# A change to a kernel

A Trainium2 kernel in Tile. Each change is traced through the code before it is run; then its result is given, and at the end why.

## The inputs

From the reference program:

~~~python
D_MODEL = 1024
BATCH = 1
SEQ = 1024
DEPTH = 1
HEAD_DIM = 64
W_FOX = (D_MODEL * 3 // 8) // HEAD_DIM * HEAD_DIM
N_HEADS_FOX = W_FOX // HEAD_DIM
CONV_CH = D_MODEL // 4
W_DIL = D_MODEL - W_FOX - CONV_CH
N_HEADS_DIL = W_DIL // HEAD_DIM
DILATION_PAIRS = ((128, 1), (512, 4), (2048, 16))
CONV_K = 31
FFN_CONV_K = 3
D_FF = ((8 * D_MODEL // 3 + 127) // 128) * 128
Q_BLOCK = 128
EPS = 1e-6
OFF_QA = 0
OFF_KA = OFF_QA + W_FOX
OFF_VA = OFF_KA + W_FOX
OFF_FA = OFF_VA + W_FOX
OFF_QB = OFF_FA + N_HEADS_FOX
OFF_KB = OFF_QB + W_DIL
OFF_VB = OFF_KB + W_DIL
OFF_GV = OFF_VB + W_DIL
OFF_GG = OFF_GV + CONV_CH
N_IN = OFF_GG + CONV_CH
kernel_name = 'hybrid_fox_dilated_conformer_convffn'
_first_inputs = setup_inputs
_narrow_inputs = setup_inputs
~~~

The reference program's inputs, by name, type and shape:

~~~text
x: float32 [1, 1024, 1024]
ln1_g: float32 [1, 1024]
w_in: float32 [1, 1024, 2822]
b_forget: float32 [1, 6]
g_out_fox: float32 [1, 384]
g_out_dil: float32 [1, 384]
conv_w: float32 [1, 31, 256]
conv_b: float32 [1, 256]
cnorm_g: float32 [1, 256]
cnorm_b: float32 [1, 256]
w_o: float32 [1, 1024, 1024]
ln2_g: float32 [1, 1024]
w_up: float32 [1, 1024, 5632]
ffn_conv_w: float32 [1, 3, 5632]
ffn_conv_b: float32 [1, 5632]
w_down: float32 [1, 2816, 1024]
g_final: float32 [1024]
~~~

## The kernel

This version passes the check below. Parts that the changes do not touch are left out, as marked.

~~~python
from itertools import chain
from contextlib import ExitStack, nullcontext
import concourse.bass as bass
import concourse.tile as tile
from concourse import mybir
from concourse._compat import with_exitstack
F32 = mybir.dt.float32
F32R = mybir.dt.float32r
BF16 = mybir.dt.bfloat16
AF = mybir.ActivationFunctionType
ALU = mybir.AluOpType
PSUM = bass.MemoryType.PSUM
P = 128
S = 1024
D = 1024
DT = D // P
NT = S // P
HALF = 512
NFOX = 6
NPAIR = 3
DFF = 2816
NFF = DFF // P
EPS = 1e-6
BIG = 1e30
WS = (2, 2, 0.6, 2, 0.6, 2, 0.6, 2)
WT = (1.4, 1.0, 1.8, 1.4, 1.4, 1.4, 2.2, 0.2)
TOTAL = sum(WS) + sum((n // 2 + 1) * w for n, w in enumerate(WT))
AHEAD = (3, 1, 1), 2
F1 = (9, 12, 14, 18, 21, 23, 27, 30)
F3 = (2, 4, 6, 14, 1, 6, 10)
FE = (0, 6, 6, 5)
ORD = (1, 6, 7, 5, 4, 2, 3)
UORD = (1, 6, 5, 3, 2, 7, 4)
PARTS = ((0, 1, 2), (3, 4, 5), (6, 7, 8))
NPR = sum(len(g) for g in PARTS)
LAST = 2 * NPR
NL = NFF - LAST
C_LN1, C_LN2, C_GF, C_GFOX, C_GDIL = 0, 8, 16, 24, 27
C_CB, C_CNG, C_CNB, C_CW = 30, 32, 34, 36
C_FW = C_CW + 62
C_FB = C_FW + 3 * 44
C_BF = C_FB + 44
N_PAR = C_BF + NFOX
@with_exitstack
def hybrid_trunk(ctx: ExitStack, tc: tile.TileContext, xT, par, win, wvf, wo, wup, wdn,
                 tri, ident, dtab, outT):
    nc = tc.nc
    V, A, G, T = nc.vector, nc.scalar, nc.gpsimd, nc.tensor
    cp = ctx.enter_context(tc.tile_pool(name="cp", bufs=1))
    wp = ctx.enter_context(tc.tile_pool(name="wp", bufs=4))
    ap_ = ctx.enter_context(tc.tile_pool(name="ap", bufs=16))
    dram = ctx.enter_context(tc.tile_pool(name="dram", bufs=1, space=bass.MemoryType.DRAM))
    A.preload_act_table_set("natural_log_exp_and_others")
    prm = cp.tile([P, N_PAR], F32, name="prm")
    onf = cp.tile([P, P], F32, name="onf")
    V.memset(onf, 1.0)
    epst = cp.tile([P, 1], F32, name="epst")
    V.memset(epst, EPS)
    def ln_exp_set():
        tc.keep_in_program_order(A.preload_act_table_set("natural_log_exp_and_others"))
    def col(c):
        return prm[:, c:c + 1]
    def act_tile(name, dt=F32R):
        return ap_.tile([P, S], dt, tag="act", name=name, bufs=16)
    def pair_tile(name, shape=None, dt=F32R):
        return ap_.tile(shape or [P, S], dt, tag="pair", name=name, bufs=8)
    def load_w(src, kt, name, hi_eng=None):
        with tc.high_priority():
            raw = wp.tile([P, 4, P], F32, tag="raw", name=f"raw_{name}", bufs=2)
            nc.sync.dma_start(raw[:, 0:kt, :], src)
            hi = wp.tile([P, 4, P], F32R, tag="wh", name=f"wh_{name}", bufs=3)
            lo = wp.tile([P, 4, P], F32R, tag="wl", name=f"wl_{name}", bufs=3)
# ... lines 73 to 80 left out
    def load_chunk(src, kt, name, **kw):
        w = []
        for k0 in range(0, kt, 4):
            n = min(4, kt - k0)
            w += load_w(src[:, k0:k0 + n, :], n, f"{name}_{k0}", **kw)
        return w
    def mm3(ps, w, x, sl, first, last, **kw):
        wh, wl = w
        xh, xl = x
        T.matmul(ps, lhsT=wh, rhs=xh[:, sl], start=first, stop=False, **kw)
        T.matmul(ps, lhsT=wh, rhs=xl[:, sl], start=False, stop=False, **kw)
        T.matmul(ps, lhsT=wl, rhs=xh[:, sl], start=False, stop=last, **kw)
    def mm_gen(ps, ws, xs, sl):
        n = len(ws)
        for i in range(n):
            mm3(ps, ws[i], xs[i], sl, i == 0, i == n - 1)
            yield
    def drain(gen):
        for _ in gen:
            pass
    def mm_all(ps, ws, xs, sl):
        drain(mm_gen(ps, ws, xs, sl))
    def colsum(ps, *srcs):
        for n, o in enumerate(srcs):
            T.matmul(ps, lhsT=onf, rhs=o, start=n == 0, stop=n == len(srcs) - 1)
    def rsqrt(out, ps, n_mean, v, t):
        A.activation(t, ps, AF.Ln, scale=1.0 / n_mean, bias=epst)
        V.tensor_scalar(v, ps, -0.5 / n_mean, -0.5 * EPS, op0=ALU.mult, op1=ALU.add)
        A.activation(out, t, AF.Exp, scale=-0.5)
        V.tensor_mul(t, out, out)
        V.tensor_mul(t, t, v)
        V.scalar_tensor_tensor(out, t, 1.5, out, op0=ALU.add, op1=ALU.mult)
    HS = [slice(0, HALF), slice(HALF, S)]
    xh_ = [[], []]
    def X(e, i, sl=slice(0, HALF)):
        return xh_[i][e // 2][:, e % 2, sl]
    YORD = (6, 7, 0, 1, 2, 3, 4, 5)
    with ExitStack() as cb_:
        bp = cb_.enter_context(tc.tile_pool(name="bp", bufs=1))
        g1c = bp.tile([P, DT], F32, name="g1c")
        A.dma_start(g1c, par[:, C_LN1:C_LN1 + DT])
        A.dma_start(prm, par)
        idf = bp.tile([P, P], F32, name="idf")
        A.dma_start(idf, ident)
        trf = bp.tile([P, P], F32, tag="tr", name="trf", bufs=1)
        A.dma_start(trf, tri)
        idb = [bp.tile([P, P], BF16, name=f"idb{r}") for r in range(2)]
        mkb = [bp.tile([P, P], BF16, name=f"mkb{r}") for r in range(2)]
        ps1 = cb_.enter_context(tc.tile_pool(name="ps1", bufs=2, space=PSUM))
        def sp_tile(name, shape=None, dt=F32):
            return bp.tile(shape or [P, S], dt, tag="sp", name=name, bufs=6)
        def y_tile(name):
            return bp.tile([P, S], F32, tag="y", name=name, bufs=4)
        def mm_ps(name):
            return ps1.tile([P, HALF], F32, tag="mm", name=name, bufs=2)
        def s_ps(name):
            return ps1.tile([P, HALF], F32, tag="sc", name=name, bufs=5)
        def pt_ps(name):
            return ps1.tile([P, HALF], F32, tag="sc", name=name, bufs=5)
        def half_rsqrt(out, ps, n_mean, name):
            v = bp.tile([P, HALF], F32, tag="ph", name=f"{name}v", bufs=2)
            t = bp.tile([P, HALF], F32, tag="pl", name=f"{name}t", bufs=2)
            rsqrt(out, ps, n_mean, v, t)
        order = (12, 14, 13, 15)
        xs = []
        acc = bp.tile([P, S], F32, tag="cbA", name="xacc", bufs=1)
# ... lines 147 to 149 left out
        for k in range(DT):
# ... lines 151 to 169 left out
            else:
                if k % 2 == 1:
                    sq = bp.tile([P, 2, S], F32, tag="VS", name=f"sq{k}", bufs=3)
                A.activation(sq[:, k % 2], xr, AF.Square)
                V.tensor_add(acc, acc, sq[:, k % 2])
        r1b = cp.tile([P, S], F32, tag="rb", name="r1b", bufs=1)
# ... lines 176 to 184 left out
        r1c = bp.tile([P, NT], F32, name="r1c")
# ... lines 186 to 197 left out
        def gates1():
            for dst, wi in ((us[1], 13), (gsg[1], 15)):
                w = load_chunk(win[wi], 8, f"w{wi}")
                for i in range(2):
                    ps = mm_ps(f"g{wi}_{i}")
                    drain(between(mm_gen(ps, w, xs, HS[i]), taps, 2))
                    V.tensor_mul(dst[:, HS[i]], ps, r1b[:, HS[i]])
        def gate_mul(c):
            A.activation(gsg[c], gsg[c], AF.Sigmoid)
            ln_exp_set()
            V.tensor_mul(us[c], us[c], gsg[c])
        def conv_taps(c):
            wc, u, y = C_CW + 31 * c, us[c], yc[c]
            V.tensor_scalar(y, u, col(wc + 30), col(C_CB + c), op0=ALU.mult, op1=ALU.add)
            yield
            for d in range(1, 31):
                V.scalar_tensor_tensor(y[:, d:], u[:, 0:S - d], col(wc + 30 - d), y[:, d:],
                                       op0=ALU.mult, op1=ALU.add)
                yield
        def between(gen, taps, every):
            for n, x in enumerate(gen):
                if n % every == every - 1:
                    next(taps, None)
                yield x
# ... lines 222 to 230 left out
        fg = bp.tile([P, NT, NFOX], F32, name="fg")
        VS = [bp.tile([P, NT, 4, 64], F32R, tag="VS", name=f"VS{p}", bufs=3) for p in range(NPAIR)]
        gate_mul(0)
        taps = conv_taps(0)
        for t in range(NT):
# ... lines 236 to 242 left out
            vf = bp.tile([P, 390], F32, tag="ev", name=f"vf{t}", bufs=2)
# ... lines 244 to 251 left out
        def proj_q(pr, out):
            QH, QL = pair_tile(f"QH{pr}"), pair_tile(f"QL{pr}")
            out["Q"] = (QH, QL)
            w = load_chunk(win[pr if pr < 3 else pr + 3], 8, f"wq{pr}")
            for i in range(2):
                ps = mm_ps(f"qps{pr}_{i}")
                yield from mm_gen(ps, w, xs, HS[i])
                qs = bp.tile([P, HALF], F32, tag="ev", name=f"qs{pr}_{i}", bufs=2)
                V.scalar_tensor_tensor(qs, ps, -0.125, r1b[:, HS[i]], op0=ALU.mult, op1=ALU.mult)
                h = HS[i]
                A.copy(QH[:, h], qs)
                G.tensor_sub(QL[:, h], qs, QH[:, h].bitcast(F32))
        def proj_k(pr, out):
            KH, KL = pair_tile(f"KH{pr}"), pair_tile(f"KL{pr}")
            out["K"] = (KH, KL)
            w = load_chunk(win[pr + 3 if pr < 3 else pr + 6], 8, f"wk{pr}")
            for i in range(2):
# ... lines 269 to 273 left out
                ks = bp.tile([P, HALF], F32, tag="ev", name=f"ks{pr}_{i}", bufs=2)
# ... lines 275 to 278 left out
        def proj_v(pr, out):
            VSp = bp.tile([P, NT, 4, 64], F32R, tag="VS", name=f"VS{pr}", bufs=3)
# ... lines 281 to 283 left out
            def turn_v(i, vs):
                tp = pt_ps(f"vtp{pr}_{i}")
                for j in range(4):
                    T.transpose(tp[:, P * j:P * j + P], vs[:, P * j:P * j + P], idf)
                src = tp.rearrange("p (t h d) -> p t h d", t=4, d=64)
                hi = VSp[:, 4 * i:4 * i + 4, 0::3, :]
                A.copy(hi, src)
                V.tensor_sub(VSp[:, 4 * i:4 * i + 4, 1:3, :], src, hi.bitcast(F32))
            for i in range(2):
                ps = mm_ps(f"vtps{pr}_{i}")
                yield from mm_gen(ps, w, xs, HS[i])
                vs = bp.tile([P, HALF], F32, tag="ev", name=f"vs{pr}_{i}", bufs=2)
# ... lines 296 to 300 left out
        def proj(pr, out):
            yield from proj_q(pr, out)
            if pr >= 3:
                yield from proj_v(pr, out)
            else:
                out["V"] = VS[pr]
            yield from proj_k(pr, out)
        def attention(pr, a, bias, fox, y, ahead):
# ... lines 309 to 311 left out
            den = [bp.tile([P, 8], F32, tag="den", name=f"den{pr}_{f}", bufs=3) for f in range(2)]
            def scores(qi):
                nk = P * (qi + 1)
                qsl = slice(P * qi, nk)
                heads = [(h, slice(64 * h, 64 * h + 64)) for h in range(2)]
                mn = [None, None]
                for h, _ in heads:
                    ws[qi, h] = sp_tile(f"w{pr}_{qi}_{h}")
                for c0 in range(0, nk, HALF):
                    m = min(HALF, nk - c0)
                    ks = slice(c0, c0 + m)
                    nm = f"{pr}_{qi}_{c0}"
                    ps = [s_ps(f"s{nm}_{h}") for h in range(2)]
                    diag = fox and c0 + m == nk
                    terms = ((QH, KH), (QL, KH), (QH, KL))
                    for n, (q, k) in enumerate(terms):
                        for h, ro in heads:
                            T.matmul(ps[h][:, 0:m], lhsT=q[ro, qsl], rhs=k[ro, ks],
                                     start=n == 0, stop=n == 2 and not diag)
                    if diag:
                        for r in range(2):
                            for h, ro in heads:
                                T.matmul(ps[h][:, m - P:m], lhsT=mkb[r][ro], rhs=idb[r][ro],
                                         start=False, stop=r == 1)
                    for h, _ in heads:
                        m2 = bp.tile([P, 1], F32, tag="mn", name=f"mn{nm}_{h}", bufs=8)
                        b = bias[h][:, ks] if fox else bias[h][:, S - nk + c0:S - nk + c0 + m]
                        V.tensor_tensor_reduce(out=ws[qi, h][:, ks], in0=ps[h][:, 0:m], in1=b, scale=1.0,
                                               scalar=3.0e38 if mn[h] is None else mn[h],
                                               op0=ALU.add, op1=ALU.min, accum_out=m2)
                        mn[h] = m2
                for h, _ in heads:
                    w = ws[qi, h]
                    A.activation(w[:, 0:nk], w[:, 0:nk], AF.Exp, scale=-1.0, bias=mn[h],
                                 accum_out=den[qi // 4][:, 4 * h + qi % 4:4 * h + qi % 4 + 1])
                yield WS[qi]
            def sums(f):
                V.reciprocal(den[f], den[f])
                tp = pt_ps(f"rdp{pr}_{f}")
                T.transpose(tp[0:8, 0:P], den[f], idf)
                row = bp.tile([8, P], F32, tag="tr", name=f"row{pr}_{f}", bufs=1)
                A.copy(row, tp[0:8, 0:P])
                nc.sync.dma_start(rdd[pr][f], row)
            def divide(i):
                r = bp.tile([P, 256], F32, tag="rdb", name=f"rdb{pr}_{i}", bufs=1)
                for h in range(2):
                    n = 4 * h + 2 * (i % 2)
                    src = rdd[pr][i // 2][n:n + 2].rearrange("(o a) s -> o (a s)", o=1)
                    nc.sync.dma_start(r[64 * h:64 * h + 64], src.broadcast_to([64, 256]))
                yi = y[:, 256 * i:256 * i + 256]
                return lambda: V.tensor_mul(yi, yi, r)
            def turn(i, h, m):
                nm = f"{pr}_{i}_{h}_{m}"
                blocks = [(2 * m, 0), (2 * m, 1), (2 * m + 1, 0), (2 * m + 1, 1)]
                if m == i:
                    blocks.pop(2)
                pt = pt_ps(f"pt{nm}")
                for b, (kt, j) in enumerate(blocks):
                    T.transpose(pt[:, P * b:P * b + P], ws[2 * i + j, h][:, P * kt:P * kt + P], idf)
                w = P * len(blocks)
                ph = bp.tile([P, HALF], F32R, tag="ph", name=f"ph{nm}", bufs=2)
                pl = bp.tile([P, HALF], F32R, tag="pl", name=f"pl{nm}", bufs=2)
                A.copy(ph[:, 0:w], pt[:, 0:w])
                V.tensor_sub(pl[:, 0:w], pt[:, 0:w], ph[:, 0:w].bitcast(F32))
                return ph, pl
            def values(i, h, m, av, phl):
                for kk in range(2):
                    kt = 2 * m + kk
                    vt = VSp[:, kt, 2 * h:2 * h + 2, :].rearrange("p f d -> p (f d)")
                    full = m < i or kk == 0
                    o = av[:, 0:256] if full else av[:, P:256]
                    r = slice(256 * kk, 256 * kk + 256 if full else 384)
                    T.matmul(o, lhsT=vt, rhs=phl[0][:, r], start=kt == 0, stop=False)
                    T.matmul(o, lhsT=vt, rhs=phl[1][:, r], start=False, stop=kt == 2 * i + 1)
            yield from scores(0)
            yield from scores(1)
            for i, h in steps:
                ro = slice(64 * h, 64 * h + 64)
                rx = slice(64 - 64 * h, 128 - 64 * h)
                if i < NT // 2 - 1 and pr >= 2:
                    yield from scores(2 * i + 2 + h)
                av = ps1.tile([P, 256], F32, tag="av", name=f"av{pr}_{i}_{h}", bufs=1)
                prev = None
                if (i % 2, h) == (1, 0):
                    sums(i // 2)
                if (i % 2, h) == (1, 1):
                    todo.append(divide(i - 1))
                for m in range(i + 1):
                    cur = turn(i, h, m)
                    yield WT[2 * i + h]
                    if (i, h, m) == AHEAD[0]:
                        yield from ahead()
                    if prev is not None:
                        values(i, h, m - 1, av, prev)
                    prev = cur
                if i < NT // 2 - 1 and pr < 2:
                    yield from scores(2 * i + 2 + h)
                values(i, h, i, av, prev)
                tmp = bp.tile([P, 256], F32, tag="yt", name=f"yt{pr}_{i}_{h}", bufs=1)
                with tc.high_priority():
                    A.copy(tmp[ro], av[rx])
                    V.tensor_add(y[ro, 256 * i:256 * i + 256], av[ro], tmp[ro])
                if (i % 2, h) == (1, 1):
                    todo.pop()()
                    divide(i)()
                    a.get("half", lambda i: None)(i // 2)
        def mix(main, fill, units):
            due = 0.0
            for weight in main:
                due += weight * units / TOTAL
                while due >= 1:
                    due -= 1
                    next(fill, None)
        at = {pr: {} for pr in range(6)}
        r2b_ = []
        def small(name):
            return bp.tile([P, NT * NFOX], F32, name=name)
# ... lines 429 to 431 left out
        V.tensor_tensor(ab, ab, fgv, op=ALU.min)
        A.activation(z, ab, AF.Exp)
        V.tensor_scalar(t2, z, 2.0, None, op0=ALU.add)
# ... lines 435 to 440 left out
        V.scalar_tensor_tensor(pl_, pl_, 1.0, z, op0=ALU.add, op1=ALU.mult)
        V.tensor_scalar(ab, fgv, 0.0, None, op0=ALU.min)
        V.scalar_tensor_tensor(ab, pl_, -2.0, ab, op0=ALU.mult, op1=ALU.add)
        def decay_sums():
# ... lines 445 to 456 left out
            ct = bp.tile([nn, P], F32, name="ct")
            V.tensor_copy(ct, ctp[0:nn, 0:P])
            cd = dram.tile([NT, NFOX, P], F32, name="cd")
            nc.sync.dma_start(cd.rearrange("t h s -> (t h) s"), ct)
            return cd
        def decay(h):
            t = cp.tile([P, S], F32, tag="rb2", name=f"cb{h}", bufs=1) if h % 2 else \
                bp.tile([P, S], F32, tag="cbA", name=f"cb{h}", bufs=1)
            src = st["cd"][:, h, :].rearrange("(o t) s -> o t s", o=1)
            nc.sync.dma_start(t.rearrange("p (t s) -> p t s", s=P), src.broadcast_to([P, NT, P]))
            return t
        def conv_norm(i):
            q, both = [], []
            def add():
                both.append(bp.tile([P, HALF], F32, tag="ev", name=f"cs{i}", bufs=2))
                G.tensor_add(both[0], yc[0][:, HS[i]], yc[1][:, HS[i]])
            def center():
                ps = pt_ps(f"cmu{i}")
                colsum(ps, both[0])
                for c in range(2):
                    V.scalar_tensor_tensor(yc[c][:, HS[i]], ps, -1.0 / 256, yc[c][:, HS[i]],
                                           op0=ALU.mult, op1=ALU.add)
            def squares():
                for c in range(2):
                    q.append(bp.tile([P, HALF], F32, tag="ph" if c else "pl", name=f"cq{i}{c}", bufs=2))
                    A.activation(q[c], yc[c][:, HS[i]], AF.Square)
                G.tensor_add(q[0], q[0], q[1])
            def scale():
                ps = pt_ps(f"cvar{i}")
                colsum(ps, q[0])
                rb = bp.tile([P, HALF], F32, tag="ev", name=f"crb{i}", bufs=2)
                half_rsqrt(rb, ps, 256, f"cr{i}")
                for c in range(2):
                    G.tensor_mul(yc[c][:, HS[i]], yc[c][:, HS[i]], rb)
                if i:
                    for c in range(2):
                        A.activation(yc[c], yc[c], AF.Silu, scale=col(C_CNG + c), bias=col(C_CNB + c))
                    ln_exp_set()
            return add, center, squares, scale
        def group_norm(ys, i, name):
            q = [bp.tile([P, HALF], F32, tag=("pl", "ph")[c % 2], name=f"{name}q{i}{c}", bufs=2)
# ... lines 498 to 504 left out
            rb = bp.tile([P, HALF], F32, tag="ev", name=f"{name}r{i}", bufs=2)
# ... lines 506 to 510 left out
        def split(dst, src, g=None, halves=(0, 1)):
            for i in halves:
                t = ap_.tile([P, 2, HALF], F32R, tag="act", name=f"y{dst}_{i}", bufs=16)
                yhl[dst][i] = t
                if g is None:
                    A.copy(t[:, 0], src[:, HS[i]])
                    G.tensor_sub(t[:, 1], src[:, HS[i]], t[:, 0].bitcast(F32))
                else:
                    A.activation(t[:, 0], src[:, HS[i]], AF.Identity, scale=col(g))
                    V.scalar_tensor_tensor(t[:, 1], src[:, HS[i]], col(g), t[:, 0].bitcast(F32),
                                           op0=ALU.mult, op1=ALU.subtract)
        def y_part(part, i):
            ts = [yhl[k][i] for k in YORD[4 * part:4 * part + 4]]
            return [(t[:, 0, :], t[:, 1, :]) for t in ts]
        def out(e, i, part):
            if part == 0:
                if e % 2 == 0:
                    xh_[i].append(pair_tile(f"x1_{i}_{e}", [P, 2, HALF], F32))
                nc.sync.dma_start(X(e, i), xT[e][:, HS[i]])
            w = load_w(wo[e][:, 4 * part:4 * part + 4], 4, f"wo{e}_{i}_{part}")
            ps = mm_ps(f"oc{e}_{i}_{part}")
            yield from mm_gen(ps, w, y_part(part, i), slice(0, HALF))
            V.tensor_add(X(e, i), ps, X(e, i))
        rdd = [[dram.tile([8, P], F32, name=f"rdd{pr}_{f}") for f in range(2)] for pr in range(6)]
        ycd = [dram.tile([P, S], F32, name=f"ycd{c}") for c in range(2)]
# ... lines 536 to 539 left out
        st = {}
        def after(gen, acts):
            for n, _ in enumerate(gen):
                yield
                if n in acts:
                    acts[n]()
        def fill1():
            at[2]["V"] = VS[2]
            steps = [*conv_norm(0), *conv_norm(1)]
            yield from after(chain(proj_q(2, at[2]), proj_k(2, at[2])), dict(zip(F1, steps)))
        def fill3():
            acc = cp.tile([P, S], F32, tag="rb2", name="rfacc", bufs=1)
            def squares(c, *hs):
                for h in hs:
                    q = acc[:, h] if c == 0 else bp.tile([P, HALF], F32, tag="ev", name=f"rfq{h.start}{c}", bufs=2)
                    A.activation(q, yf[c][:, h], AF.Square)
                    if c:
                        G.tensor_add(acc[:, h], acc[:, h], q)
            def norm(i):
                ps = pt_ps(f"rfps{i}")
                colsum(ps, acc[:, HS[i]])
                rb = bp.tile([P, HALF], F32, tag="ev", name=f"rf{i}", bufs=2)
                half_rsqrt(rb, ps, 384, f"rfr{i}")
                for c in range(3):
                    G.tensor_mul(yf[c][:, HS[i]], yf[c][:, HS[i]], rb)
# ... lines 565 to 570 left out
        def last_fill():
            for part in range(2):
                for e in range(DT):
                    yield from out(e, 0, part)
                    if part:
                        acc = r2b_[0][:, HS[0]]
                        q = bp.tile([P, HALF], F32, tag="ev", name=f"xq{e}", bufs=2) if e else acc
                        A.activation(q, X(e, 0), AF.Square)
                        if e:
                            V.tensor_add(acc, acc, q)
                    elif e == 0:
                        r2b_.append(cp.tile([P, S], F32, tag="rb", name="r2b", bufs=1))
# ... lines 583 to 586 left out
        def start(pr):
            fox = pr < 3
            y = cp.tile([P, S], F32, tag="rb2", name="y4", bufs=1) if pr == 4 else y_tile(f"y{pr}")
# ... lines 590 to 592 left out
            else:
                if pr == 3:
                    st["tab"] = bp.tile([P, S], F32, tag="cbA", name="dil_tab", bufs=1)
                    nc.sync.dma_start(st["tab"], dtab)
                bias = [st["tab"]] * 2
            def ahead():
                if pr < 5:
                    drain(fills[pr])
                    mains[pr + 1] = start(pr + 1)
                    for _ in range(AHEAD[1] if pr else 1):
                        yield next(mains[pr + 1])
# ... lines 604 to 606 left out
        def dil_half(i):
            group_norm(yd, i, "rd")
            for c in range(3):
                split(3 + c, yd[c], C_GDIL + c, [i])
        at[5]["half"] = dil_half
        for pr in range(6):
            mix(mains[pr] if pr else between(mains[pr], taps, 2), fills[pr], (30, 32, 49, 48, 48, 66)[pr])
# ... lines 614 to 635 left out
    fp = ctx.enter_context(tc.tile_pool(name="fp", bufs=1, reuse_waits="tile"))
    ps2 = ctx.enter_context(tc.tile_pool(name="ps2", bufs=8, space=PSUM, reuse_waits="tile"))
    def bank(name):
        return ps2.tile([P, HALF], F32, tag="up", name=name, bufs=8)
    def cb_tile(name, shape=None, dt=F32):
        return fp.tile(shape or [P, 2, HALF], dt, tag="cb", name=name, bufs=12)
    def x_tile(name):
        return fp.tile([P, 2, HALF], F32, tag="x", name=name, bufs=4)
    def ur_tile(name, shape=None):
        return fp.tile(shape or [P, S], F32, tag="ur", name=name, bufs=2)
    ring = []
    START = "RwwwwRw"
    def raw_tile(name, shape=None):
        ring.append(START[len(ring)] if len(ring) < len(START) else ring[-7])
        if ring[-1] == "R":
            return wp.tile(shape or [P, 4, P], F32, tag="raw", name=name, bufs=2)
        return fp.tile(shape or [P, 4, P], F32, tag="rw2", name=name, bufs=5)
    tb = [x_tile(f"tb{k}") for k in range(4)]
    sq2 = ur_tile("sq2", [P, 2, HALF])
    r2vt = cp.tile([P, 2, HALF], F32, tag="rb2", name="r2vt", bufs=1)
    comb = {}
    def half_pair(name, pool, dt=F32):
        if pool == "a":
            return ap_.tile([P, 2, HALF], dt, tag="act", name=name, bufs=16)
        return cb_tile(name, None, dt)
    def comb_split(b, k, src):
        t = comb[b, k] = half_pair(f"{b}_{k}", place[b, k], F32R)
        A.copy(t[:, 0, :], src)
        V.tensor_sub(t[:, 1, :], src, t[:, 0, :].bitcast(F32))
    def wsum(j, src=None, n=4):
        if src is None:
            src = {11: wup[j][:, 0:4], 12: wup[j][:, 4:8],
                   21: wup[NFF + j][:, 0:4], 22: wup[NFF + j][:, 4:8]}
        def tile_(name):
            return raw_tile(f"{name}_{j}")[:, 0:n]
        def block(b):
            t = tile_(f"a{b}")
            nc.sync.dma_start(t, src[b])
            return t
        with tc.high_priority():
            a11, a21, a22 = block(11), block(21), block(22)
            s1 = tile_("s1")
            V.tensor_add(s1, a21, a22)
            s2 = tile_("s2")
            V.tensor_sub(s2, s1, a11)
            V.tensor_sub(a21, a11, a21)
            a12 = block(12)
            s4 = tile_("s4")
            V.tensor_sub(s4, a12, s2)
        return {1: a11, 2: a12, 3: s4, 4: a22, 5: s1, 6: s2, 7: a21}
    PROD = {1: "b11", 2: "b21", 3: "b22", 4: "t4", 5: "t1", 6: "t2", 7: "t3"}
    FULL = slice(0, HALF)
    wcount = [0]
    def wsplit(j, n, t, nk=4, eng=G):
        with tc.high_priority():
            wcount[0] += 1
            pool, tag, b = (fp, "x", 1) if wcount[0] % 4 == 0 else (wp, "", 3)
            hi = pool.tile([P, 4, P], F32R, tag=f"{tag}wh", name=f"wh{j}_{n}", bufs=b)[:, 0:nk]
            lo = pool.tile([P, 4, P], F32R, tag=f"{tag}wl", name=f"wl{j}_{n}", bufs=b)[:, 0:nk]
            A.copy(hi, t)
            eng.tensor_sub(lo, t, hi.bitcast(F32))
        return [(hi[:, k, :], lo[:, k, :]) for k in range(nk)]
    def prod(ps, n, w, x=None, first=True, **kw):
        x = x or [comb[PROD[n], k] for k in range(4)]
        x = [(t[:, 0, :], t[:, 1, :]) for t in x]
        for k in range(len(w)):
            mm3(ps, w[k], x[k], FULL, first and k == 0, k == len(w) - 1, **kw)
    free = {"a": 0, "c": 0}
    place = {(b, k): "c" if b in ("t2", "t3", "t4") else "a" for b in PROD.values() for k in range(4)}
    def slot_tile(name, shape, dt=F32):
        pool = max(free, key=lambda p: free[p])
        assert free[pool] > 0
        free[pool] -= 1
        if pool == "a":
            return ap_.tile(shape, dt, tag="act", name=name, bufs=16), pool
        return cb_tile(name, shape, dt), pool
    td = [dram.tile([P, 7, HALF], F32, tag=f"td{p}", name=f"td{p}") for p in range(NPR)]
    hd = [dram.tile([P, S], F32, tag=f"hd{p}", name=f"hd{p}") for p in range(NL)]
    def up(j, then):
        ws = wsum(j)
        urg, urv = ur_tile(f"urg{j}"), ur_tile(f"urv{j}")
        sc = cp.tile([P, 2, HALF], F32, tag="rb2", name=f"sc{j}", bufs=1)
        u1, u2 = sc[:, 0, :], sc[:, 1, :]
        h0, h1, g0, g1 = urv[:, HS[0]], urv[:, HS[1]], urg[:, HS[0]], urg[:, HS[1]]
        M = {}
# ... lines 721 to 731 left out
        def evict():
            for n, (m, need, f) in enumerate(rules):
                if n not in done and m in M and done.issuperset(need):
                    f()
                    done.add(n)
# ... lines 737 to 744 left out
    cvs = {}
    def conv_first(j, ur, cc, v):
        wc = C_FW + 3 * (NFF * v + j)
        A.activation(cc, ur, AF.Identity, scale=col(wc + 2), bias=col(C_FB + NFF * v + j))
    def conv_tap(j, ur, cc, v, d):
        wc = C_FW + 3 * (NFF * v + j)
        V.scalar_tensor_tensor(cc[:, d:], ur[:, 0:S - d], col(wc + 2 - d), cc[:, d:],
                               op0=ALU.mult, op1=ALU.add)
    def cg_tile(j):
        return cp.tile([P, S], F32, tag="rb", name=f"cg{j}", bufs=1)
    def cv_tile(j):
        cvs[j] = x_tile(f"cv{j}")
        return cvs[j].rearrange("p i s -> p (i s)")
    def store(j):
        if j >= LAST:
            return [lambda: nc.sync.dma_start(hd[j - LAST], cvs[j].rearrange("p i s -> p (i s)"))]
        if j % 2 == 0:
            return []
        p, b1, b2 = j // 2, cvs.pop(j - 1), cvs.pop(j)
        b11, b12, b21, b22 = b1[:, 0], b1[:, 1], b2[:, 0], b2[:, 1]
        tiles = []
        def diffs():
            nc.sync.dma_start(td[p][:, 0, :], b11)
            nc.sync.dma_start(td[p][:, 5:7, :], b2)
            tiles.extend((x_tile(f"ta{p}"), x_tile(f"tb{p}")))
            ta, tb = tiles
            V.tensor_sub(ta[:, 1], b22, b12)
            V.tensor_sub(tb[:, 0], b12, b11)
        def sums():
            ta, tb = tiles
            V.tensor_add(ta[:, 0], ta[:, 1], b11)
            nc.sync.dma_start(td[p][:, 1:3, :], ta)
        def rest():
            ta, tb = tiles
            G.tensor_sub(tb[:, 1], ta[:, 0], b21)
            nc.sync.dma_start(td[p][:, 3:5, :], tb)
        return [diffs, sums, rest]
    def gate(j, urg, urv):
        cg, cv = cg_tile(j), cv_tile(j)
        for ur, cc, v in ((urg, cg, 0), (urv, cv, 1)):
            conv_first(j, ur, cc, v)
            for d in (1, 2):
                conv_tap(j, ur, cc, v, d)
        A.activation(cg, cg, AF.Silu)
        V.tensor_mul(cv, cv, cg)
        for f in store(j):
            f()
    SORD = (1, 4, 6, 7, 5, 2, 3)
    FIRST, FRONT = 4, 3
    NP = len(SORD)
    ur, gated, tail = {}, {}, {}
    def after(j, n, new=None):
        urg, urv = ur[j]
        if n == 0:
            gated[j] = (new or cg_tile)(j), cv_tile(j)
        cg, cv = gated[j]
        if n == 0:
            conv_first(j, urv, cv, 1)
            conv_tap(j, urv, cv, 1, 1)
        elif n == 1:
            conv_first(j, urg, cg, 0)
            conv_tap(j, urv, cv, 1, 2)
        elif n == 2:
            conv_tap(j, urg, cg, 0, 1)
        elif n == 3:
            conv_tap(j, urg, cg, 0, 2)
        elif n == 4:
            A.activation(cg, cg, AF.Silu)
            V.tensor_mul(cv, cv, cg)
            tail[j] = store(j)
    def pipeline(n_last):
        hl, M, raw = {}, {}, {}
        def load(j, b):
            src = {11: wup[j][:, 0:4], 12: wup[j][:, 4:8], 21: wup[NFF + j][:, 0:4], 22: wup[NFF + j][:, 4:8]}[b]
            raw[j, b] = raw_tile(f"a{b}_{j}")
            nc.sync.dma_start(raw[j, b], src)
# ... lines 821 to 833 left out
        SRC = {1: 11, 4: 22, 6: "s2", 7: 21, 5: "s1", 2: 12, 3: "s4"}
        def prep(g):
            j, n = FIRST + g // NP, SORD[g % NP]
            if j < n_last:
                hl[g] = wsplit(j, n, raw[j, SRC[n]], eng=G if (g - FRONT) % NP in (4, 5) else V)
        def evict(j, k):
            if k == 0:
                M[j, "u1"] = cp.tile([P, HALF], F32, tag="rb2", name=f"u1_{j}", bufs=1)
# ... lines 842 to 870 left out
        for j in range(FIRST, n_last):
            nxt = j + 1 < n_last
            for k, n in enumerate(SORD):
# ... lines 874 to 898 left out
                if k < 4:
                    after(j - 1, k + 1)
                if k >= 4 and tail.get(j - 1):
                    tail[j - 1].pop(0)()
                if k == 6:
                    after(j, 0)
                    if nxt:
                        wsums(j + 1, 4)
        evict(n_last - 1, 6)
        for n in range(1, 5):
            after(n_last - 1, n)
        for f in tail[n_last - 1]:
            f()
    hc = {}
    jobs = [(g, n, p) for g in range(len(PARTS)) for n in ORD for p in PARTS[g]]
    loaded = {}
    def feed():
        while jobs and sum(free.values()):
            g, n, p = jobs.pop(0)
            i = ORD.index(n)
            c = (i + 1) // 2
            if (p, c) not in loaded:
                t = loaded[p, c] = x_tile(f"tr{p}_{c}")
                if c:
                    nc.sync.dma_start(t, td[p][:, 2 * c - 1:2 * c + 1, :])
# ... lines 924 to 927 left out
            hc[p, n] = t, pool
            A.copy(t[:, 0, :], src)
            (V if (i + p) % 3 else G).tensor_sub(t[:, 1, :], src, t[:, 0, :].bitcast(F32))
    def release(n):
        for k in range(4):
            free[place[PROD[n], k]] += 1
        feed()
    HT = ((0, 0), (1, 0), (0, 1), (1, 1), (2, 0), (2, 1), (3, 0), (3, 1))
    slots = [("o", e, 0) for e in range(DT)] + [(j, i, q) for j, i in HT for q in range(4)]
    pro = pipeline(NFF - 1)
    LATE = [slots.index(s) for s in ((1, 0, 3), (3, 0, 2), (3, 0, 3))]
    raws, ws_, ps_, gone = {}, {}, {}, set()
    acc2 = r2b[:, HS[1]]
    g1 = [half_pair(f"g1_{k}", "c") for k in range(4)]
    b11, b21 = [[tb[k][:, r, :] for k in range(4)] for r in range(2)]
    b12, b22 = [[g1[k][:, r, :] for k in range(4)] for r in range(2)]
    def slot_load(s):
        j, i, q = slots[s]
        src = wo[i][:, 4:8] if j == "o" else wup[j + NFF * (q % 2)][:, 4 * (q // 2):4 * (q // 2) + 4]
        raws[s] = raw_tile(f"d{s}")
        nc.sync.dma_start(raws[s], src)
    def slot_prep(s):
        ws_[s] = wsplit("s", s, raws.pop(s), eng=G if s < 11 or s % 4 == 3 else V)
    def slot_mm(s):
        j, i, q = slots[s]
        w = ws_.pop(s)
        if j == "o":
            ps_[s] = bank(f"o{i}")
            prod(ps_[s], 0, w, x=y_last)
        elif i == 0:
            ps_[j, q] = bank(f"p{j}_{q}")
            prod(ps_[j, q], 1 if q < 2 else 2, w, skip_group_check=True)
        else:
            prod(ps_[j, q % 2], 5 if q < 2 else 3, w, first=False, skip_group_check=True)
    def slot_evict(s):
        j, i, q = slots[s]
        gone.add(s)
        if j == "o":
            x = X(i, 1)
            V.tensor_add(x, ps_[s], x)
            A.activation(acc2 if i == 0 else r2vt[:, 1] if i == DT - 1 else sq2[:, i % 2], x, AF.Square)
            return 1
        if q < 2:
            return 0
        if (i, q) == (0, 2):
            ur[j] = [cp.tile([P, S], F32, tag=t, name=f"ur{j}{t}", bufs=1) for t in ("rb2", "rb")] if j == 1 else                 [ur_tile(f"ur{j}_{c}") for c in range(2)]
        u = ur[j][q - 2][:, HS[i]]
        if i == 0:
            A.copy(u, ps_[j, q])
            V.tensor_add(u, ps_[j, q - 2], u)
            return 1
        A.copy(u, ps_[j, q - 2])
        return 0
    def scaled(dst, e, i):
        V.scalar_tensor_tensor(dst, X(e, i), col(C_LN2 + e), r2b[:, HS[i]], op0=ALU.mult, op1=ALU.mult)
    def jobs_():
        for r, b in enumerate((b11, b21)):
            for k in range(4):
                def f(r=r, b=b, k=k):
                    scaled(b[k], 4 * r + k, 0)
                    comb_split(("b11", "b21")[r], k, b[k])
                yield 0, 2, f
        def norm():
            ps = bank("r2ps1")
            colsum(ps, acc2, r2vt[:, 1, :])
            rsqrt(r2b[:, HS[1]], ps, D, r2vt[:, 0, :], r2vt[:, 1, :])
        yield 9, 4, norm
        for k in range(4):
            def f(k=k):
                scaled(b12[k], k, 1)
                V.tensor_sub(b12[k], b12[k], b11[k])
                comb_split("t1", k, b12[k])
            yield 0, 3, f
        for k in range(4):
            def f(k=k):
                scaled(b22[k], 4 + k, 1)
                comb_split("b22", k, b22[k])
            yield 0, 2, f
        yield LATE[0] + 1, 1, lambda: slot_evict(LATE[0])
        def combos(k):
            V.tensor_sub(b22[k], b22[k], b12[k])
            comb_split("t2", k, b22[k])
            yield 2
            V.tensor_sub(b11[k], b22[k], b11[k])
            comb_split("t3", k, b11[k])
            yield 2
            V.tensor_sub(b21[k], b22[k], b21[k])
            comb_split("t4", k, b21[k])
            yield 2
        def conv(j, new=None):
            for n in range(5):
                after(j, n, new)
                yield 2
        def stored(j):
            for f in tail[j]:
                f()
                yield 2
        def late():
            for s in LATE[1:]:
                slot_evict(s)
                yield 1
        def x_cg(j):
            return x_tile(f"cg{j}").rearrange("p i s -> p (i s)")
        for first, gen in ((0, combos(0)), (0, combos(1)), (21, conv(0, x_cg)), (0, combos(2)), (0, combos(3)),
                           (25, conv(1, x_cg)), (0, stored(1)), (32, conv(2)), (35, late()), (35, pro_steps())):
            while True:
                got = []
                def f(gen=gen, got=got):
                    got.append(next(gen, None))
                    return got[0]
                yield first, None, f
                if got[0] is None:
                    break
    def pro_steps():
        for n in range(5):
            next(pro)
            yield 1
    def spread():
        todo = jobs_()
        job = next(todo)
        for s in range(FRONT):
            slot_load(s)
        for s in range(FRONT):
            slot_prep(s)
            slot_load(s + FRONT)
        units = 0
        def work(units):
            nonlocal job
            while units > 0 and job and job[0] <= s:
                u = job[2]()
                units -= (job[1] if job[1] is not None else u) or 0
                job = next(todo, None)
            return units
        for s in range(len(slots)):
            units = min(units, 2) + 4
            if slots[s][0] == 3 and slots[s][1]:
                while LATE[-1] not in gone:
                    work(1)
            slot_mm(s)
            if s and s - 1 not in LATE:
                units -= slot_evict(s - 1)
            if 3 <= s < 2 + DT - 1:
                V.tensor_add(acc2, acc2, sq2[:, (s - 2) % 2])
                units -= 1
            n = s + FRONT
            if n < len(slots):
                slot_prep(n)
                units -= n >= 11 and n % 4 != 3
                if n + FRONT < len(slots):
                    slot_load(n + FRONT)
            else:
                units = work(99)
                assert job is None
                next(pro)
            units = work(units)
        assert job is None
        slot_evict(len(slots) - 1)
        after(FIRST - 1, 0)
        drain(pro)
    with tc.manual_schedule(engines={nc.vector.engine, nc.scalar.engine, nc.gpsimd.engine}):
        spread()
    ur_last = up(NFF - 1, release)
    us_ = [cp.tile([P, 2, HALF], F32, tag="rb2", name="u2_0", bufs=1)]
    for g, prs in enumerate(PARTS):
        nk = len(prs)
        k0 = 2 * prs[0]
        for m in range(4):
            ka, kb = slice(k0, k0 + nk), slice(k0 + nk, k0 + 2 * nk)
            ws = wsum(f"d{g}_{m}", {11: wdn[m][:, ka], 12: wdn[m][:, kb],
                                    21: wdn[m + 4][:, ka], 22: wdn[m + 4][:, kb]}, nk)
            if (g, m) == (0, 1):
                gate(NFF - 1, *ur_last)
                ln_exp_set()
                us_.append(ur_tile("u2_1", [P, 2, HALF]))
            u2 = us_[m // 2][:, m % 2, :]
            c11, c12, c21, c22 = [X(m + 4 * r, i) for r in range(2) for i in range(2)]
            for n in ORD:
                w = wsplit(f"d{g}_{m}", n, ws[n], nk)
                ps = bank(f"d{n}_{g}_{m}")
                prod(ps, n, w, x=[hc[p, n][0] for p in prs])
                with tc.high_priority():
                    if n == 1 and g == 0:
                        A.copy(u2, ps)
                    for c in {1: (c11, u2), 2: (c11,), 3: (c12,), 4: (), 5: (c12, c22), 6: (u2,), 7: (c21, c22)}[n]:
                        if (n, g) != (1, 0) or c is not u2:
                            V.tensor_add(c, ps, c)
                    if n == 4:
# ... lines 1115 to 1123 left out
    for j in range(NL):
        raw = x_tile(f"hr{j}").rearrange("p i s -> p (i s)")
        nc.sync.dma_start(raw, hd[j])
        hh, hl = (slot_tile(f"h{n}{j}", [P, S], F32R)[0] for n in "hl")
# ... lines 1128 to 1134 left out
        raw = raw_tile(f"rl{e}")[:, 0:NL]
# ... lines 1136 to 1139 left out
    QW, QN = 256, S // 256
    def half_of(q):
        c = QW * q % HALF
        return QW * q // HALF, slice(c, c + QW)
    def finish(q, fa, sq):
        qsl = slice(QW * q, QW * q + QW)
        hsl = half_of(q)
        ps = bank(f"fps{q}")
        colsum(ps[:, 0:QW], fa[:, 0, :], *sq)
        rf_ = fa[:, 1, :]
        rsqrt(rf_, ps[:, 0:QW], D, fa[:, 2, :], fa[:, 3, :])
        for g in range(2):
            o = slot_tile(f"fo{q}_{g}", [P, 4, QW])[0]
            for e4 in range(4):
                x_ = X(4 * g + e4, *hsl)
                if e4 < 3 - (g and q == QN - 1):
                    V.scalar_tensor_tensor(o[:, e4, :], x_, col(C_GF + 4 * g + e4), rf_,
                                           op0=ALU.mult, op1=ALU.mult)
                else:
                    G.tensor_mul(o[:, e4, :], x_, rf_)
            nc.sync.dma_start(outT[4 * g:4 * g + 4, :, qsl].rearrange("e p s -> p e s"), o)
    todo = None
# ... lines 1162 to 1190 left out
        todo = (q, fa, [sq] if q == QN - 1 else [])
    finish(*todo)
def kernel(x, ln1_g, w_in, b_forget, g_out_fox, g_out_dil, conv_w, conv_b, cnorm_g, cnorm_b,
# ... lines 1194 to 1197 left out
    def arr(a):
        return np.asarray(a, dtype=np.float32)
    def cols(v):
        return arr(v).reshape(-1, P).T
    def chunks(w):
        k, n = w.shape
        return np.ascontiguousarray(w.reshape(k // P, P, n // P, P).transpose(2, 1, 0, 3))
# ... lines 1205 to 1233 left out
    aps = {k: nc.dram_tensor(f"in_{k}", v.shape, F32, kind="ExternalInput").ap() for k, v in ins.items()}
    aps["outT"] = nc.dram_tensor("outT", (DT, P, S), F32, kind="ExternalOutput").ap()
# ... lines 1236 to 1240 left out
~~~

## The check

Each version is built for the chip and then run in the instruction-level simulator with its race detector on. The run must end, and the outputs must be finite and agree with the reference within bounds. A version can fail by a data race, a semaphore race, a deadlock, NaN or inf, wrong values, a read of memory that it has not written, or a refusal by the build. The simulator fills memory that was never written with NaN and refuses most reads of bytes that still belong to an earlier tile. Tile gives a tile its slot at its first write; tiles of one tag take their slots in the order in which the code first writes them, while other ready work may be reordered; a deadlock over slots is found when the kernel is built.

## Change 1, to the kernel above

~~~diff
--- before.py
+++ after.py
@@ -383,15 +383,26 @@
                     r = slice(256 * kk, 256 * kk + 256 if full else 384)
                     T.matmul(o, lhsT=vt, rhs=phl[0][:, r], start=kt == 0, stop=False)
                     T.matmul(o, lhsT=vt, rhs=phl[1][:, r], start=False, stop=kt == 2 * i + 1)
+            def finish(i, h, m, av, phl):
+                values(i, h, m, av, phl)
+                if m < i:
+                    return
+                ro = slice(64 * h, 64 * h + 64)
+                rx = slice(64 - 64 * h, 128 - 64 * h)
+                tmp = bp.tile([P, 256], F32, tag="yt", name=f"yt{pr}_{i}_{h}", bufs=1)
+                with tc.high_priority():
+                    A.copy(tmp[ro], av[rx])
+                    V.tensor_add(y[ro, 256 * i:256 * i + 256], av[ro], tmp[ro])
+                if (i % 2, h) == (1, 1):
+                    todo.pop()()
+                    divide(i)()
+                    a.get("half", lambda i: None)(i // 2)
             yield from scores(0)
             yield from scores(1)
+            prev = None
             for i, h in steps:
-                ro = slice(64 * h, 64 * h + 64)
-                rx = slice(64 - 64 * h, 128 - 64 * h)
                 if i < NT // 2 - 1 and pr >= 2:
                     yield from scores(2 * i + 2 + h)
-                av = ps1.tile([P, 256], F32, tag="av", name=f"av{pr}_{i}_{h}", bufs=1)
-                prev = None
                 if (i % 2, h) == (1, 0):
                     sums(i // 2)
                 if (i % 2, h) == (1, 1):
@@ -402,19 +413,13 @@
                     if (i, h, m) == AHEAD[0]:
                         yield from ahead()
                     if prev is not None:
-                        values(i, h, m - 1, av, prev)
-                    prev = cur
+                        finish(*prev)
+                    if m == h == 0:
+                        avs = ps1.tile([P, 2, 256], F32, tag="av", name=f"av{pr}_{i}", bufs=1)
+                    prev = i, h, m, avs[:, h], cur
                 if i < NT // 2 - 1 and pr < 2:
                     yield from scores(2 * i + 2 + h)
-                values(i, h, i, av, prev)
-                tmp = bp.tile([P, 256], F32, tag="yt", name=f"yt{pr}_{i}_{h}", bufs=1)
-                with tc.high_priority():
-                    A.copy(tmp[ro], av[rx])
-                    V.tensor_add(y[ro, 256 * i:256 * i + 256], av[ro], tmp[ro])
-                if (i % 2, h) == (1, 1):
-                    todo.pop()()
-                    divide(i)()
-                    a.get("half", lambda i: None)(i // 2)
+            finish(*prev)
         def mix(main, fill, units):
             due = 0.0
             for weight in main:
@@ -658,10 +663,18 @@
         if pool == "a":
             return ap_.tile([P, 2, HALF], dt, tag="act", name=name, bufs=16)
         return cb_tile(name, None, dt)
+    low = []
+    def comb_low():
+        if low:
+            low.pop()()
     def comb_split(b, k, src):
-        t = comb[b, k] = half_pair(f"{b}_{k}", place[b, k], F32R)
+        t = half_pair(f"{b}_{k}", place[b, k], F32R)
         A.copy(t[:, 0, :], src)
-        V.tensor_sub(t[:, 1, :], src, t[:, 0, :].bitcast(F32))
+        comb_low()
+        def f():
+            V.tensor_sub(t[:, 1, :], src, t[:, 0, :].bitcast(F32))
+            comb[b, k] = t
+        low.append(f)
     def wsum(j, src=None, n=4):
         if src is None:
             src = {11: wup[j][:, 0:4], 12: wup[j][:, 4:8],
@@ -947,7 +960,7 @@
         raws[s] = raw_tile(f"d{s}")
         nc.sync.dma_start(raws[s], src)
     def slot_prep(s):
-        ws_[s] = wsplit("s", s, raws.pop(s), eng=G if s < 11 or s % 4 == 3 else V)
+        ws_[s] = wsplit("s", s, raws.pop(s), eng=G if s < 11 else V)
     def slot_mm(s):
         j, i, q = slots[s]
         w = ws_.pop(s)
@@ -992,6 +1005,7 @@
             colsum(ps, acc2, r2vt[:, 1, :])
             rsqrt(r2b[:, HS[1]], ps, D, r2vt[:, 0, :], r2vt[:, 1, :])
         yield 9, 4, norm
+        yield 0, 1, comb_low
         for k in range(4):
             def f(k=k):
                 scaled(b12[k], k, 1)
@@ -1001,9 +1015,10 @@
         for k in range(4):
             def f(k=k):
                 scaled(b22[k], 4 + k, 1)
+                if k == 3:
+                    slot_evict(LATE[0])
                 comb_split("b22", k, b22[k])
-            yield 0, 2, f
-        yield LATE[0] + 1, 1, lambda: slot_evict(LATE[0])
+            yield 0 if k < 3 else LATE[0] + 1, 2, f
         def combos(k):
             V.tensor_sub(b22[k], b22[k], b12[k])
             comb_split("t2", k, b22[k])
@@ -1014,10 +1029,37 @@
             V.tensor_sub(b21[k], b22[k], b21[k])
             comb_split("t4", k, b21[k])
             yield 2
-        def conv(j, new=None):
-            for n in range(5):
-                after(j, n, new)
+        def conv_value(j):
+            gated[j] = [None, cv_tile(j)]
+            conv_first(j, ur[j][1], gated[j][1], 1)
+            yield 0
+            for d in (1, 2):
+                conv_tap(j, ur[j][1], gated[j][1], 1, d)
                 yield 2
+        def conv_gate(j):
+            cg = gated[j][0] = x_tile(f"cg{j}").rearrange("p i s -> p (i s)")
+            conv_first(j, ur[j][0], cg, 0)
+            yield 0
+            for d in (1, 2):
+                conv_tap(j, ur[j][0], cg, 0, d)
+                yield 2
+            A.activation(cg, cg, AF.Silu)
+            yield 0
+        def conv_end(j):
+            comb_low()
+            cg, cv = gated[j]
+            V.tensor_mul(cv, cv, cg)
+            tail[j] = store(j)
+            yield 2
+        def turns(*gens):
+            gens = list(gens)
+            while gens:
+                for g in list(gens):
+                    u = next(g, None)
+                    if u is None:
+                        gens.remove(g)
+                    else:
+                        yield u
         def stored(j):
             for f in tail[j]:
                 f()
@@ -1026,10 +1068,11 @@
             for s in LATE[1:]:
                 slot_evict(s)
                 yield 1
-        def x_cg(j):
-            return x_tile(f"cg{j}").rearrange("p i s -> p (i s)")
-        for first, gen in ((0, combos(0)), (0, combos(1)), (21, conv(0, x_cg)), (0, combos(2)), (0, combos(3)),
-                           (25, conv(1, x_cg)), (0, stored(1)), (32, conv(2)), (35, late()), (35, pro_steps())):
+        for first, gens in ((0, [combos(0)]), (0, [combos(1)]), (21, [conv_value(0), combos(2)]),
+                            (0, [conv_gate(0), combos(3)]), (24, [conv_value(1), conv_end(0)]),
+                            (24, [conv_gate(1)]), (32, [conv_value(2), conv_end(1)]), (32, [conv_gate(2), stored(1)]),
+                            (0, [conv_end(2)]), (35, [late()]), (35, [pro_steps()])):
+            gen = turns(*gens)
             while True:
                 got = []
                 def f(gen=gen, got=got):
@@ -1072,7 +1115,7 @@
             n = s + FRONT
             if n < len(slots):
                 slot_prep(n)
-                units -= n >= 11 and n % 4 != 3
+                units -= n >= 11
                 if n + FRONT < len(slots):
                     slot_load(n + FRONT)
             else:
~~~

### Trace

1. Hunks in order.
 - Attention: `values`, the `yt` copy and the division move into `finish(i, h, m, av, phl)`, one turn late. Tag `av` becomes `[P, 2, 256]`, one tile per `i`.
 - `comb_split`: the low-part subtract is deferred through the list `low`, and `comb[b, k]` is set only then.
 - `slot_prep`: `eng` is V for every s >= 11.
 - `jobs_`: `comb_low` after `norm`; `slot_evict(LATE[0])` moves inside b22's k == 3 job.
 - `conv` becomes `conv_value`, `conv_gate`, `conv_end`, interleaved by `turns`; every cg comes from `x_tile` (tag `x`, bufs 4). The job list is reordered.
 - `spread`: unit accounting follows.

2. PSUM in attention. `avs` is 2*256*4 = 2048 bytes, one bank; mm 2 + sc 5 + av 1 = 8 banks. Does head 1's `start` damage head 0? `prev` is consumed in order, so for i = 1 the sequence is (1,0,0), (1,0,1), (1,1,0), (1,1,1). Head 0's group has stopped at kt = 3 before head 1's kt = 0 matmul clears the bank's bits. The Trainium skill, on PSUM, says `first_mm` clears bits and not data, so columns 0:256 stay readable. Head 0's A.copy and V.tensor_add read the bank that head 1's matmuls write, and Tile serialises same-bank accesses of two engines within a tensor. The definition of `steps` is left out; h = 0 before h = 1 is assumed.

3. Tags `ph`/`pl` (2 each) and `todo`. At (2,0,0) `finish(1,1,1)` runs while the new turn's ph/pl are pending. For pr 5 it calls `dil_half(0)`, whose `group_norm` takes ph/pl too (lines partly left out). Its tiles may wait for `values(2,0,0)`, which needs only `avs`, free after `finish`'s two reads; attention is outside the manual schedule, so that ready matmul can go first. `todo` gets one entry at (1,1) and pops it at (2,0), before the next append at (3,1).

4. Does the later `dil_half(0)` come too late for `last_fill`? Part 1 starts at the 33rd step (8 outs of 4). TOTAL is 11.8 + 26.8 = 38.6. Weights mixed before the call, with scores 0 and 1 consumed by `ahead`: 14.0 up to the end of (1,1), plus 0.6 and 1.4, making 16.0. 16.0 * 66 / 38.6 = 27 steps. `yhl[3..5][0]` is set in time.

5. Deferred subtract: is any src overwritten before its turn? Pending b22,3 is flushed in combos(0)'s first `comb_split`, which had changed only b22[0]. Pending t2,0 (b22[0]) is flushed after b11[0] is rewritten, t3,0 after b21[0] is, and t4,0 after b22[1] is. None of those touches the pending source.

6. Are the `comb` keys set before `prod` looks them up?
 - b21 is needed at slot 10. All eight b11/b21 jobs finish at s = 5. At s = 9 units are 2 + 4 - 1 = 5; norm takes 4 and `comb_low` 1, so b21,3 is set at s = 9.
 - t1 is needed at slot 16. Jobs: t1,0 at s = 10, then 11, 12, 13; b22,0 at s = 14 flushes t1,3.
 - b22 is needed at slot 18. b22,1 at 15, b22,2 at 16. At s = 17 units are 4 - 1 = 3; b22,3 takes 2, then combos(0)'s first step flushes b22,3. It is set one slot ahead.
 `slot_evict(15)` writes tag `rb` after the last `scaled` read of r2b, so that order holds.

7. Data of the convs. conv_value(0) at 21 follows evict(19); the 24 entry follows evict(23), which runs in s = 24 before `work`; the 32 entries follow evict(31). Both halves of each ur are present.

8. Tag `x`, four slots, first taken by tb[0..3]. Walked by hand:
 - cv0: takes tb[0], whose last reader, t4,0's subtract, was flushed in combos(1).
 - cg0: takes tb[1], released by combos(2)'s first flush.
 - cv1: takes tb[2], released in combos(3).
 - conv_end(0): `comb_low()` flushes t4,3 and frees tb[3]; the multiply frees cg0. `store(0)` returns [] since 0 % 2 == 0.
 - cg1: takes one of those two slots. Live: cv0, cv1, cg1; one free.
 - conv_value(2): `cv_tile(2)` takes the last one. Live: cv0, cv1, cg1, cv2.
 - conv_end(1): `V.tensor_mul(cv, cv, cg)` frees cg1; `store(1)` pops cv0 and cv1 as b1, b2 and returns diffs, sums, rest.

9. Next entry: `(32, [conv_gate(2), stored(1)])`. `turns` runs conv_gate(2) first: `cg = gated[j][0] = x_tile(f"cg{j}")...` and `conv_first` writes cg2 on ScalarE. Live: cv0, cv1, cv2, cg2, all four. Then stored(1) calls diffs: `x_tile(f"ta{p}"), x_tile(f"tb{p}")` and `V.tensor_sub(ta[:, 1], b22, b12)`. Which slot can ta take?
 - cv0 (b11, b12): read by this subtract, by the tb one, and by `V.tensor_add(ta[:, 0], ta[:, 1], b11)`, all needing ta or tb.
 - cv1 (b21, b22): read by this subtract and by `rest`.
 - cv2: needed by conv_end(2) and by the later store of pair 2/3.
 - cg2: last read by conv_end(2)'s multiply, later on VectorE than ta's subtract.

10. Could VectorE do cg2's taps and multiply first? The block is under `tc.manual_schedule(engines={nc.vector.engine, ...})`, which takes VectorE as written: ta's subtract stands before the two gate taps and before conv_end(2). So ta waits for a slot that only work behind its own subtract, in VectorE's order or through data, frees. In the old code conv(2) had no `x_cg`, so its cg was `cg_tile` on tag `rb`; stored(1) also preceded cv2, leaving two x slots for ta and tb. The new `conv_gate` drops that distinction for j = 2.

11. Remaining places. `slot_prep` on V for s = 11, 15, ... is an SBUF subtract, legal there. The `x_tile` view of cg is `[P, 1024]`, matching the ur shapes. `stored` and `late` otherwise keep their code.

12. Weighing: attention and the deferred subtract hold, the tightest being b21,3 and b22,3, each one slot before use. The fault is in tag `x`: five live tiles (cv0, cv1, cv2, cg2, ta) for four slots, with VectorE in fixed order. It does not depend on timing and should be met when the kernel is built, as a slot deadlock. What remains uncertain is how strictly the manual schedule holds the order.

Verdict before the run: it deadlocks (chance of passing: 7 in 100).

### Result

The version deadlocked.

~~~text
DeadlockException: Deadlock detected!
Tile a11_5_6793 (needed by I-6794, InstDMACopy from kernel.py::833) is waiting for a slot of tag 'raw' of pool 'wp' (bufs=2); all of that tag's slots are held by a11_4_6711, a22_4_6715.
Tile ta0_6660 (needed by I-6662, InstTensorTensor from kernel.py::784) is waiting for a slot of tag 'x' of pool 'fp' (bufs=4); all of that tag's slots are held by cg2_6656, cv0_6358, cv1_6547, cv2_6615.
If the tiles on a line above must be live at the same time, raise bufs= for their tag or give some of them another tag.
  line 1279, in kernel: with tile.TileContext(nc) as tc:
~~~

## Trying a fix

Step 9 found it: ta0_6660 is ta, and cv0_6358, cv1_6547, cv2_6615 and cg2_6656 hold all four x slots. Moving only cg2 would leave tb waiting, so stored(1) must precede cv2 as well. The raw wait is likely downstream of the stalled VectorE.

~~~diff
--- before.py
+++ after.py
@@ -1071,5 +1071,6 @@
         for first, gens in ((0, [combos(0)]), (0, [combos(1)]), (21, [conv_value(0), combos(2)]),
                             (0, [conv_gate(0), combos(3)]), (24, [conv_value(1), conv_end(0)]),
-                            (24, [conv_gate(1)]), (32, [conv_value(2), conv_end(1)]), (32, [conv_gate(2), stored(1)]),
+                            (24, [conv_gate(1)]), (24, [conv_end(1)]), (0, [stored(1)]),
+                            (32, [conv_value(2)]), (32, [conv_gate(2)]),
                             (0, [conv_end(2)]), (35, [late()]), (35, [pro_steps()])):
             gen = turns(*gens)
~~~

After conv_end(1), x holds cv0 and cv1, so ta and tb fit. The sums and rest steps release cv0 and cv1 before cv2 and cg2 are written, all on work already placed. Unit totals, the threshold 32 for ur[2] and the order before late() stay. The remaining risk is a fault hidden later, in the partly printed pipeline or in attention, or a raw wait that has its own cause. Chance of passing: 84 in 100.

The patched version passed the check.

The pass shows that the slot deadlock is gone and that the `raw` wait needed no edit; the patched version was not run on a chip. The patch cures the fault and gives up two interleavings, `conv_value(2)` with `conv_end(1)` and `conv_gate(2)` with `stored(1)`. "stored(1) must precede cv2" is too strong: `diffs` and `sums` would be enough, since cv0 has no reader after them.

## Why change 1 failed

The rule is the printed `bufs=4` of tag `x`, together with the order that `tc.manual_schedule` fixes on VectorE: a new tile's slot has to be released by work, on any engine or DMA, that does not itself wait for that tile's first write, through data or through a fixed engine order.

In the kernel before the change, two things protected these lines. `conv(2)` used `cg_tile` on tag `rb`, and `stored(1)` came before it. The patched version restores the second and keeps `x_tile` for cg2, so the order alone was enough to mend.

On a chip. The build stops while the instructions are being ordered, so no program exists and nothing reaches a chip.

The trace in hindsight. Steps 8 to 10 decided it.

Recounted and holding: TOTAL 38.6, 27 fill steps against 32, b21,3 set at s = 9, b22,3 flushed at s = 17, and the live sets of step 8.

The result settles the doubt left in step 12, how strictly the manual schedule holds VectorE's order. Step 2 rested on an assumed order in `steps`, and step 3 on partly left-out lines of `group_norm`; the patched version keeps both pieces of code and passes the check.

To carry over. When jobs are interleaved under a fixed engine order, list the live tiles of each tag at every first write, and check that the slot the new tile needs is freed by work that does not stand behind that write, neither in an engine's fixed order nor through data. The freeing work may be on another engine or a DMA, as with the GpSimd subtract in `rest`, which reads cv1.
